# A change to a kernel

A Trainium2 kernel in raw Bass. Each change is traced through the code before it is run; then its result is given, and at the end why.

## The inputs

From the reference program:

~~~python
D_MODEL = 1024
BATCH = 1
SEQ = 256
DEPTH = 2
N_A_LAYERS = DEPTH // 2
N_B_LAYERS = DEPTH - N_A_LAYERS
N_DENSE = (DEPTH + 1) // 2
N_MOE = DEPTH // 2
CONV_K = 31
N_HEADS = 16
HEAD_DIM = D_MODEL // N_HEADS
MOBA_BLOCK = 256
MOBA_TOPK = 3
Q_CHUNK = 32
D_FF = ((8 * D_MODEL // 3 + 255) // 256) * 256
N_EXPERTS = 8
TOP_K_EXPERTS = 2
D_FF_EXPERT = 7 * D_MODEL // 2
ALPHA = (2.0 * DEPTH) ** 0.25
BETA = (8.0 * DEPTH) ** -0.25
LN_EPS = 1e-5
NEG_INF = -1e30
ADA_INIT = 0.5
DEPTH_2 = 1
CHUNK = 64
N_PREV_CHUNKS = 8
BAND = (N_PREV_CHUNKS + 1) * CHUNK
HEAD_DIM_2 = 64
N_HEADS_ATTN = 8
N_HEADS_RWKV = 8
D_ATTN = N_HEADS_ATTN * HEAD_DIM_2
D_RWKV = N_HEADS_RWKV * HEAD_DIM_2
REL_CLIP = 128
DECAY_LORA = 64
AAA_LORA = 64
MV_LORA = 32
GATE_LORA = 160
N_GROUPS = 4
EXPERTS_PER_GROUP = 8
N_EXPERTS_2 = N_GROUPS * EXPERTS_PER_GROUP
TOP_K_IN_GROUP = 2
D_EXPERT = 256
D_PLE = 256
DEEPNORM_ALPHA = (2 * DEPTH_2) ** 0.25
DEEPNORM_BETA = (8 * DEPTH_2) ** -0.25
Q0 = 0
def setup_inputs(seed=0):
    out = dict(first_inputs(seed))
    for name, value in second_inputs(seed + 1).items():
        if name != "x":
            out[name + "_2"] = value
    return out
def setup_inputs(seed=0):
    import zlib
    import numpy as np
    out = dict(_drawn_inputs(seed))
    spreads = {}
    factors = {'ada_b': 3.056,
     'conv_in_b': 4.486,
     'conv_dw_b': 4.397,
     'conv_norm_b': 5.362,
     'conv_out_b': 3.159,
     'kv_ada_b': 4.901,
     'router_b': 2.863,
     'rel_bias_2': 36.92,
     'decay_up_2': 7.658,
     'aaa_base_2': 6.919,
     'k_k_2': 54.183,
     'k_a_2': 8.0,
     'r_k_2': 3.43,
     'gn_g_2': 29.677,
     'gn_b_2': 38.956,
     'router_grp_bias_2': 8.0,
     'router_exp_bias_2': 21.713,
     'w_branch_attn_2': 2.682}
    for name, (base, spread) in spreads.items():
        noise = np.random.default_rng([zlib.crc32(name.encode()), seed]).standard_normal(out[name].shape)
        drawn = base * np.exp(spread * noise) if base else spread * noise
        out[name] = jnp.asarray(drawn.astype(out[name].dtype))
    for name, factor in factors.items():
        out[name] = (out[name] * factor).astype(out[name].dtype)
    return out
~~~

## The kernel

This version passes the check below. Parts that the changes do not touch are left out, as marked.

~~~python
import math
from contextlib import ExitStack
import concourse.bass as bass
from concourse import mybir
F32 = mybir.dt.float32
F32R = mybir.dt.float32r
I32 = mybir.dt.int32
ALU = mybir.AluOpType
ACT = mybir.ActivationFunctionType
AX = mybir.AxisListType.X
P = 128
UNIT = 2048
PE_BLOCKS = 3
SLOTS = 128
RAW, SPLIT = 6, 3
# ... lines 16 to 25 left out
            self.sems[name] = self.ctx.enter_context(self.nc.semaphore(name.replace(" ", "_")))
        return self.sems[name]
    def mark(self, label, sem, value):
        self.marks[label] = (sem, value)
    def at(self, label):
        if label not in self.marks and not self.known:
            return self.sem("stored"), 1
        sem, value = self.marks.get(label) or self.known[label]
        return self.sem(sem), value
class Engine:
    def __init__(self, tally, eng, name):
        self.t, self.eng, self.name = tally, eng, name
        self.stage = "start"
        self.last = None
    def tick(self, label=None):
        name = f"{self.name} {self.stage}"
        self.t.count[name] = self.t.count.get(name, 0) + 1
        self.last = (name, self.t.count[name])
        if label:
            self.t.mark(label, *self.last)
        return self.t.sem(name)
    def own(self):
        return self.t.sem(self.last[0]), self.last[1]
# ... lines 49 to 52 left out
        self.per = together * f // 512
# ... lines 54 to 61 left out
    at, n = {}, 0
# ... lines 63 to 68 left out
        at[name] = n
        n += rows
    return at, n
def block_pair(nc, A, out, known):
    D, S = 1024, A["x"].shape[1]
    KT, TT = D // P, S // P
    DEPTH = A["ada_w"].shape[0]
    ALPHA = (2.0 * DEPTH) ** 0.25
    HEADS, HEADS2, DA = 16, 8, 512
# ... lines 78 to 87 left out
    def add(key, w, c0, cols=256, kt=KT, split=True, r0=0):
        src = w[r0:r0 + kt * P, c0:c0 + cols].rearrange("(k p) n -> p k n", p=P)
        units.append((key, split, kt, cols, src))
# ... lines 91 to 106 left out
    late = [("ada", 1, j) for j in range(8)]
    def down(j):
        add(("ffn2", j), w2, 0, D, 2, r0=256 * j)
        for _ in range(3):
            if late:
                key = late.pop(0)
# ... lines 113 to 133 left out
    for n in range(m1.N):
        e, c = divmod(n, m1.per)
        for h in range(2):
            for what, c0 in ((0, 512 * c), (2, m1.f + 512 * c)):
                src = w13[e, 512 * h:512 * h + 512, c0:c0 + 512].rearrange("(k p) n -> p k n", p=P)
                moe_src[m1.first + m1.unit(n, what + h)] = [src[:, 2 * i:2 * i + 2, :] for i in range(2)]
            src = w2[e, 512 * c + 256 * h:512 * c + 256 * h + 256, :].rearrange("(k p) n -> p k n", p=P)
# ... lines 141 to 166 left out
    for n in range(m2.N):
        for h in range(2):
# ... lines 169 to 172 left out
            src = A["exp_down_2"][0][2 * n + h].rearrange("(k p) n -> p k n", p=P)
            moe_src[m2.first + m2.unit(n, 4 + h)] = [src[:, i:i + 1, :] for i in range(2)]
    for j in range(4):
        add(("pg", j), A["ple_gate_2"][0], 256 * j)
    add(("pp", 0), A["ple_proj_2"][0], 0, D, 2)
    at_unit = {u[0]: n for n, u in enumerate(units)}
    split_before = [0]
    for u in units:
        split_before.append(split_before[-1] + u[1])
    with ExitStack() as ctx:
# ... lines 183 to 188 stand in the diff
        bank = [ctx.enter_context(nc.psum_tensor(f"bank{i}", [P, 512], F32)) for i in range(8)]
        xT = sb("xT", [P, KT, S])
        arena = nc.sbuf_base
        Hh, Hl = sb("Hh", [P, KT, S], F32R), sb("Hl", [P, KT, S], F32R)
        g_at = nc.sbuf_base
        Gh, Gl = sb("Gh", [P, KT, S], F32R), sb("Gl", [P, KT, S], F32R)
        GhF = nc.alloc_sbuf_tensor_at("GhF", [P, KT, S], F32, offset=g_at)
        GlF = nc.alloc_sbuf_tensor_at("GlF", [P, KT, S], F32, offset=g_at + 4 * KT * S)
        tA, tB, tD, scr, tC = (sb(n, [P, KT, S]) for n in ("tA", "tB", "tD", "scr", "tC"))
        xg_hi = nc.alloc_sbuf_tensor_at("xg_hi", [P, 8, KT, P], F32R, offset=arena)
        xg_lo = nc.alloc_sbuf_tensor_at("xg_lo", [P, 8, KT, P], F32R, offset=arena + 4 * 8 * KT * P)
        cols = sb("cols", [P, KT, NROW])
        mods = sb("mods", [P, NV, KT])
        uT_at = nc.sbuf_base
        uT = sb("uT", [P, KT, PAD + S])
        psel = nc.alloc_sbuf_tensor_at("psel", [P, TT, 8 * P], F32R, offset=uT_at)
        gb = sb("gb", [P, KT])
        ident = sb("ident", [P, P])
        means = sb("means", [P, P])
# ... lines 208 to 213 stand in the diff
        fold = sb("fold", [P, len(FOLDS), 2, KT])
        alibi = sb("alibi", [P, 3 * P])
        pr = sb("pr", [P, 3, 3 * P])
# ... lines 217 to 219 left out
        before = sb("before", [P, P])
        slots = sb("slots", [P, 8 * P])
        part = sb("part", [P, 1])
        lower = sb("lower", [P, 8, 8])
        EM, GM = 32, 4
        pselT_at = nc.sbuf_base
# ... lines 226 to 231 stand in the diff
        RT = pr[:, :, :].rearrange("p a b -> p (a b)")[:, 0:12 * TT * EM].rearrange("p (r a e) -> p r a e", r=12, a=TT)
        m_iu = sb("m_iu", [P, P])[:, :]
        eLC = sb("eLC", [P, 4, 4])
# ... lines 235 to 237 left out
        mask = sb("mask", [P, 9, GM])
# ... lines 239 to 241 left out
        raw_landed = [ctx.enter_context(nc.semaphore(f"raw_landed{i}")) for i in range(RAW)]
        for i in range(RAW):
# ... lines 244 to 246 left out
        def weights(n):
            key, split, kt, c, _ = units[n]
            if split:
                s = split_before[n] % SPLIT
                return view(ring_hi, s, kt, c), view(ring_lo, s, kt, c)
# ... lines 252 to 258 stand in the diff
            b = GROUPS[group][i % len(GROUPS[group])]
            if T.occupant.get(b):
                pe.eng.wait_ge(*T.at("ev " + T.occupant[b]))
            T.occupant[b] = job
            T.banks[job] = b
            return bank[b]
        def ps(job):
            return bank[T.known.get("bank", {}).get(job, 0)]
# ... lines 267 to 280 left out
        flat = lambda t: t[:, :, :].rearrange("p a b -> p (a b)")
        uF = flat(uT)
        rel = prT[0:HEADS2, 0, :]
        du, gu1, gu2 = (flat(scr)[:, 512 * i:512 * i + 512] for i in range(3))
# ... lines 285 to 287 left out
        prF, prTF, sF, gF = flat(pr), flat(prT), flat(scr), flat(GhF)
        m_su, m_sl16, m_d16 = (alibi[:, P * i:P * i + P] for i in range(3))
        m_o32, m_o64, m_d64 = prF[:, 1024:1152], prTF[:, 1024:1152], uF[:, 2048:2176]
        four = lambda t: t.rearrange("p (i n) -> p i n", i=4)
        bc4 = lambda m: m.unsqueeze(1).to_broadcast([P, 4, P])
# ... lines 293 to 305 stand in the diff
        hid = [flat(tC)[:, 1024 + 512 * i:1536 + 512 * i] for i in range(2)]
        p_in = uF[:, 0:512].rearrange("p (a d) -> p a d", a=TT)
        cpad = scr[:, 0, :].rearrange("p (k m) -> p k m", k=KT)
        pairs = [(0, p) for p in range(12)] + [(2, p) for p in range(4)] + [(1, p) for p in range(12)]
        at_pair = {p: n for n, p in enumerate(pairs)}
# ... lines 311 to 314 left out
        def split_hi(act, upto):
            while nxt["act"] <= min(upto, len(units) - 1):
# ... lines 317 to 320 left out
                key, split, kt, c, _ = units[n]
# ... lines 322 to 327 left out
                nc.scalar.activation(ring_hi[:, i % SPLIT, 0:kt * c], ring_raw[:, n % RAW, 0:kt * c],
                                     ACT.Copy).then_inc(T.sem("hi_done"), 1)
        def split_lo(dve, upto):
            while nxt["dve"] <= min(upto, len(units) - 1):
# ... lines 332 to 335 left out
                key, split, kt, c, _ = units[n]
# ... lines 337 to 348 left out
        def attention(pe, name, heads, Q, K, V, between=None):
            mm = nc.tensor.matmul
            bank_o = {}
            for i in range(heads + 3):
                if i < heads:
# ... lines 354 to 359 left out
                    mm(b[:, P:3 * P], Q[r, k, P:S], K[r, k, :], start=True, stop=True).then_inc(pe.tick(f"mm {name} s {h}"), 1)
# ... lines 361 to 370 left out
                if i >= 3:
                    h = i - 3
                    k, r = h // 2, slice(64 * (h % 2), 64 * (h % 2) + 64)
                    if h % 2 == 0:
                        bank_o[k] = take(pe, f"{name} o {k}", "C")
# ... lines 376 to 378 left out
                    hs = slice(64 * h, 64 * h + 64)
                    mm(b[r, 0:S], V[:, 0, hs], prT[:, h % 3, 0:2 * P], start=True, stop=False,
                       skip_group_check=True)
                    mm(b[r, P:S], V[:, 1, hs], prT[:, h % 3, 2 * P:3 * P], start=False, stop=True,
                               skip_group_check=True).then_inc(pe.tick(f"mm {name} o {h}"), 1)
# ... lines 384 to 391 stand in the diff
            def each(n, one):
                def body(b):
                    for i in range(n):
                        last = one(b, i)
                    return last
                return body
            pe.eng.wait_ge(*T.at("lora landed"))
            for j in range(2):
# ... lines 400 to 404 left out
                def gate(b, i):
                    mm(b[:, i * S:(i + 1) * S], blk(gu1, i), tB[:, 5, :], start=True, stop=False)
                    return mm(b[:, i * S:(i + 1) * S], blk(gu2, i), tB[:, 6, :], start=False, stop=True)
                job(f"gg {j}", each(2, gate), ["sigmoid g"])
            pe.eng.wait_ge(*T.at("chunk masks"))
            for a in range(TT):
                job(f"vtok {a}", each(4, lambda b, i: nc.tensor.transpose(
                    b[:, i * P:(i + 1) * P], tB[:, i, a * P:(a + 1) * P], ident[:, :])), ["mix 7"])
            for name, tile, w in (("ss", lambda k: tC[:, k, :], "k squared"), ("rk", lambda k: tC[:, k, :], "r k")):
                for j in range(2):
# ... lines 415 to 499 stand in the diff
                                                                   tile(2 * j + i), start=True, stop=True)), [w])
        def rwkv_act(act):
# ... lines 502 to 504 left out
            run(tB[0:64, 7, :], tB[0:64, 4, :], ACT.Tanh).then_inc(act.tick("tanh w"), 1)
            run(tB[:, 5:7, :], tB[:, 5:7, :], ACT.Sigmoid).then_inc(act.tick("sigmoid g"), 1)
            for j in range(2):
# ... lines 508 to 516 left out
                run(gg[:, 2 * j:2 * j + 2, :], ps(f"gg {j}")[:, :].rearrange("p (k t) -> p k t", k=2),
                             ACT.Copy).then_inc(act.tick(f"ev gg {j}"), 1)
            T.mark("w a g", *act.last)
            for a in range(TT):
                act.eng.wait_ge(*T.at(f"mm vtok {a}"))
                run(Vtok[:, a, :], ps(f"vtok {a}")[:, :], ACT.Copy).then_inc(act.tick(f"ev vtok {a}"), 1)
# ... lines 523 to 530 left out
            run(GhF[:, 0:4, :], four(uF[:, 0:1024]), ACT.Exp).then_inc(act.tick(), 1)
            run(GhF[:, 4:8, :], four(uF[:, 0:1024]), ACT.Exp, scale=-1.0).then_inc(act.tick(), 1)
            run(four(uF[:, 1024:2048]), four(uF[:, 1024:2048]), ACT.Exp).then_inc(act.tick(), 1)
            ends = GhF[:, 0:4, :].rearrange("p k (c t) -> p k c t", t=64)[:, :, :, 63]
# ... lines 535 to 578 stand in the diff
                act.eng.wait_ge(*T.at(f"mm gv {j}"))
                run(GhF[:, 4 + 2 * j:6 + 2 * j, :], ps(f"gv {j}")[:, :].rearrange("p (k t) -> p k t", k=2),
# ... lines 581 to 583 left out
            run(Gh[:, 0:4, :], yT, ACT.Copy).then_inc(act.tick("Gh wb"), 1)
        def rwkv_dve(dve):
# ... lines 586 to 597 left out
            for k in range(4):
                for c in range(4):
                    cs = slice(64 * c, 64 * c + 64)
                    nc.vector.tensor_tensor_scan(uF[:, 256 * k + 64 * c:256 * k + 64 * c + 64],
                                                          ones[:, 0:64], tC[:, k, cs], 0.0, ALU.mult, ALU.add).then_inc(dve.tick(), 1)
# ... lines 603 to 628 left out
            tt(rt_, rt_, GhF[:, 0:4, :], ALU.mult).then_inc(dve.tick(), 1)
            tt(kt_, kt_, GhF[:, 4:8, :], ALU.mult).then_inc(dve.tick(), 1)
            tt(bt_, bt_, GhF[:, 4:8, :], ALU.mult).then_inc(dve.tick(), 1)
            stt(at_.rearrange("p k t -> p (k t)"), at_.rearrange("p k t -> p (k t)"), -1.0,
                         uF[:, 1024:2048], ALU.mult, ALU.mult).then_inc(dve.tick(), 1)
            T.mark("decayed", *dve.last)
            for j in range(2):
                s = slice(2 * j, 2 * j + 2)
                dve.eng.wait_ge(*T.at(f"mm rk {j}"))
# ... lines 638 to 698 stand in the diff
                dve.eng.wait_ge(*T.at("mm gm 1"))
                stt(o, ps(f"gm {j}")[:, :], -1.0 / 64, o, ALU.mult, ALU.add).then_inc(dve.tick(f"ev gm {j}"), 1)
# ... lines 701 to 704 left out
            tt(yT, yT, GhF[:, 4:8, :], ALU.mult).then_inc(dve.tick(), 1)
            dve.eng.wait_ge(*dve.own())
            for k in range(4):
                ts(yT[:, k, :], yT[:, k, :], col("gn_g_2", k), col("gn_b_2", k), ALU.mult, ALU.add).then_inc(dve.tick(), 1)
            dve.eng.wait_ge(*dve.own())
            tt(yT, yT, bonus, ALU.add).then_inc(dve.tick(), 1)
            dve.eng.wait_ge(*dve.own())
            tt(yT, yT, gg, ALU.mult).then_inc(dve.tick("y out"), 1)
            dve.eng.wait_ge(*T.at("Gh wb"))
            tt(Gh[:, 4:8, :], yT, Gh[:, 0:4, :].bitcast(F32), ALU.subtract).then_inc(dve.tick("Gl wb"), 1)
# ... lines 715 to 739 left out
        def moe_pe(pe, m, H):
            mm, eng, nm = nc.tensor.matmul, pe.eng, m.name
            U, SB = m.first, split_before[m.first]
            tok = [ring[:, (SB + 2) % SPLIT, :].rearrange("p (a d) -> p a d", a=TT) for ring in (ring_hi, ring_lo)]
# ... lines 744 to 903 left out
        def moe_act(act, m):
            run, eng, nm = nc.scalar.activation, act.eng, m.name
            U, SB = m.first, split_before[m.first]
# ... lines 907 to 985 left out
        def moe_dve(dve, m):
            tt, ts, stt = nc.vector.tensor_tensor, nc.vector.tensor_scalar, nc.vector.scalar_tensor_tensor
            eng, nm, E = dve.eng, m.name, m.E
            U, SB = m.first, split_before[m.first]
# ... lines 990 to 1275 left out
        tiles = lambda t, n: [t[:, P * i:P * i + P] for i in range(n)]
# ... lines 1277 to 1317 left out
        def softmax_exp(act, name, heads, dst, between=None):
# ... lines 1319 to 1380 left out
        def _(eng):
# ... lines 1382 to 1388 left out
            flat = lambda ap: ap
# ... lines 1390 to 1438 left out
            def spread():
                sp.eng.wait_ge(*T.at("m1 done"))
                sp.eng.wait_ge(*T.at("rel ready"))
                for h in range(HEADS2):
                    row = rel[h:h + 1, :]
                    src = bass.AP(row.tensor, row.offset + P - 1, [list(row.ap[0]), [-1, P], [1, S]])
                    small_load("bias landed", relb[:, h, :], src)
            def lora():
                sp.eng.wait_ge(*T.at("z ln3 7"))
# ... lines 1448 to 1450 left out
                sp.eng.wait_ge(*T.at("gu2 cleared"))
                small_load("lora landed", gu2[96:P, :], A["gate_up_2"][0, P:P + 32, :])
            for n, (key, split, kt, c, src) in enumerate(units):
# ... lines 1454 to 1461 left out
                if key == ("rw", 7):
                    lora()
                if key == ("gb", 0):
                    sp.eng.wait_ge(*T.at("m1 done"))
                    small_load("m2 router landed", rw[:, :, 0:32], A["router_exp_2"][0].rearrange("(k p) n -> p k n", p=P))
                    small_load("m2 router landed", rw[:, :, 32:36], A["router_grp_2"][0].rearrange("(k p) n -> p k n", p=P))
                    small_load("m2 router landed", rbias[:, 0:32], A["router_exp_bias_2"].to_broadcast([P, 32]))
                    small_load("m2 router landed", rbias[:, 32:36], A["router_grp_bias_2"].to_broadcast([P, 4]))
# ... lines 1470 to 1475 stand in the diff
                        sp.eng.wait_ge(T.sem("hi_done"), split_before[m] + 1)
                        sp.eng.wait_ge(T.sem("lo_done"), split_before[m] + 1)
                    else:
                        sp.eng.wait_ge(T.sem("unit_done"), m + 1)
                if src is None:
                    for h in range(2):
                        part = moe_src[n][h]
                        dst = ring_raw[:, n % RAW, 1024 * h:1024 * h + 1024]
                        if len(part.shape) == 3:
                            dst = dst.rearrange("p (k n) -> p k n", k=part.shape[1])
                        eng.dma_start(dst, part).then_inc(raw_landed[n % RAW], 16)
                    continue
                dst = view(ring_raw, n % RAW, kt, c)
                half = kt // 2
                for h in range(2):
                    eng.dma_start(dst[:, h * half:(h + 1) * half, :], src[:, h * half:(h + 1) * half, :])\
                       .then_inc(raw_landed[n % RAW], 16)
            y = tB[:, :, :].rearrange("p (a k) t -> p a (k t)", a=TT)
            for a in range(TT):
                sp.eng.wait_ge(*T.at(f"out {a}"))
# ... lines 1496 to 1498 left out
        def _(eng):
# ... lines 1500 to 2348 left out
        A = {name: nc.dram_tensor(f"in_{name}", arrays[f"in_{name}"].shape,
                                  _mybir.dt.from_np(arrays[f"in_{name}"].dtype), kind="ExternalInput").ap()
             for name in _INS}
        out = nc.dram_tensor("out_0", inputs["x"].shape, _mybir.dt.float32, kind="ExternalOutput").ap()
        return nc, block_pair(nc, A, out, known)
    _, known = program({})
    nc, _ = program(known)
    r = _run(nc, [arrays], core_ids=[0])
    return r.results[0]["out_0"]
~~~

## The check

Each version is built for the chip and then run in the instruction-level simulator with its race detector on. The run must end, and the outputs must be finite and agree with the reference within bounds. A version can fail by a data race, a semaphore race, a deadlock, NaN or inf, wrong values, a read of memory that it has not written, or a refusal by the build. The simulator fills memory that was never written with NaN and refuses most reads of bytes that still belong to an earlier tile.

## Change 1, to the kernel above

~~~diff
--- before.py
+++ after.py
@@ -183,6 +183,7 @@
         T = Tally(nc, ctx, known)
         def sb(name, shape, dt=F32):
             return ctx.enter_context(nc.sbuf_tensor(name, shape, dt))
+        raw_at = -(-nc.sbuf_base // 32) * 32
         ring_raw = sb("ring_raw", [P, RAW, UNIT])
         ring_hi = sb("ring_hi", [P, SPLIT, UNIT], F32R)
         ring_lo = sb("ring_lo", [P, SPLIT, UNIT], F32R)
@@ -208,6 +209,7 @@
         mh_at = nc.sbuf_base
         mh = sb("mh", [P, 8, P], F32R)
         stat = nc.alloc_sbuf_tensor_at("stat", [P, 2, S], F32, offset=mh_at)
+        turn2 = nc.alloc_sbuf_tensor_at("turn2", [P, 512], F32, offset=mh_at + 2048)
         eps = sb("eps", [P, 2])
         warm = sb("warm", [P, 1])
         FOLDS = {"ffnin": (0, 0, 4, 3), "kv": (1, 2, 1, 0), "q": (1, 1, 1, 0), "m1": (2, 1, 4, 3)}
@@ -226,6 +228,11 @@
         pselT = sb("pselT", [P, 8, S], F32R)
         convd = nc.alloc_sbuf_tensor_at("convd", [P, KT, S], F32, offset=pselT_at)
         relb = nc.alloc_sbuf_tensor_at("relb", [P, HEADS2, S], F32, offset=pselT_at)
+        held = {k: raw_at + 4 * UNIT * (at_unit[("w_out", k)] % RAW) for k in range(2)}
+        XA2 = nc.alloc_sbuf_tensor_at("XA2", [P, HEADS2, P], F32, offset=held[0])
+        ZV2 = nc.alloc_sbuf_tensor_at("ZV2", [P, 512], F32, offset=held[0] + 4096)
+        ArbT2 = nc.alloc_sbuf_tensor_at("ArbT2", [P, HEADS2, P], F32, offset=held[1])
+        ArkT2 = nc.alloc_sbuf_tensor_at("ArkT2", [P, HEADS2, P], F32, offset=held[1] + 4096)
         first_slot = {m.name: sb(f"first_slot_{m.name}", [P, m.E]) for m in (m1, m2)}
         rw = sb("rw", [P, KT, EM + GM])
         rbias = sb("rbias", [P, EM + GM])
@@ -252,7 +259,8 @@
             return view(ring_raw, n % RAW, kt, c), None
         def landed(e, n):
             e.eng.wait_ge(T.sem(f"raw_landed {n % RAW}"), 32 * (n // RAW + 1))
-        GROUPS = {"A": [0, 1, 2, 3], "B": [4, 5], "C": [6, 7], "D": [4, 5, 6, 7]}
+        GROUPS = {"A": [0, 1, 2, 3], "B": [4, 5], "C": [6, 7], "D": [4, 5, 6, 7],
+                  "q0": [0, 1, 2], "q1": [3, 4, 5], "state": [7], "y": [6]}
         def take(pe, job, group="A"):
             i = T.rot.get(group, 0)
             T.rot[group] = i + 1
@@ -293,13 +301,18 @@
         rt_, kt_, bt_, at_ = tA[:, 0:4, :], tA[:, 4:8, :], tC[:, 4:8, :], tD[:, 0:4, :]
         bonus, gg = tC[:, 0:4, :], tD[:, 4:8, :]
         Vtok = tB[:, 4:8, :].rearrange("p (a k) t -> p a (k t)", a=TT)
-        XA = flat(tB)[:, 0:1024].rearrange("p (h t) -> p h t", h=HEADS2)
-        ArbT = uF[:, 0:1024].rearrange("p (h t) -> p h t", h=HEADS2)
-        ArkT = uF[:, 1024:2048].rearrange("p (h t) -> p h t", h=HEADS2)
-        mS, mAt, mSt = (prF[:, 0:512], prTF[:, 0:512]), prF[:, 512:1024], prTF[:, 512:1024]
-        mT = stat[:, :, :].rearrange("p a b -> p (a b)")
-        ktok, btok, ZV, Pm = (gF[:, 512 * i:512 * i + 512] for i in range(4))
-        U, Sbd = sF[:, 0:512], sF[:, 512:1024]
+        by_h = lambda t: t.rearrange("p (h t) -> p h t", h=HEADS2)
+        ktok, btok, ZV1, Pm = (gF[:, 512 * i:512 * i + 512] for i in range(4))
+        XA = by_h(flat(tB)[:, 0:1024]), XA2[:, :, :]
+        ArbT = by_h(uF[:, 0:1024]), ArbT2[:, :, :]
+        ArkT = by_h(uF[:, 1024:2048]), ArkT2[:, :, :]
+        ZV = ZV1, ZV2[:, :]
+        rF = flat(relb)
+        mS = (prF[:, 0:512], prTF[:, 0:512]), (rF[:, 0:512], rF[:, 512:1024])
+        mAt = prF[:, 512:1024], rF[:, 1024:1536]
+        mSt = prTF[:, 512:1024], rF[:, 1536:2048]
+        mT = stat[:, :, :].rearrange("p a b -> p (a b)"), turn2[:, :]
+        U, Sc = sF[:, 0:512], sF[:, 512:768].rearrange("p (i v) -> p i v", i=4)
         yT = scr[:, 4:8, :]
         mh_hi, mh_lo = mh[:, 0:4, :], mh[:, 4:8, :]
         gate_act = [flat(tC)[:, 512 * i:512 * i + 512] for i in range(2)]
@@ -384,8 +397,8 @@
         def rwkv_pe(pe):
             mm = nc.tensor.matmul
             pe.stage = "rwkv"
-            def job(name, body, waits=()):
-                b = take(pe, name)
+            def job(name, body, waits=(), group="A"):
+                b = take(pe, name, group)
                 for label in waits:
                     pe.eng.wait_ge(*T.at(label))
                 body(b).then_inc(pe.tick("mm " + name), 1)
@@ -415,85 +428,180 @@
                     job(f"{name} {j}", each(2, lambda b, i: mm(b[:, i * S:(i + 1) * S], m_d64,
                                                                    tile(2 * j + i), start=True, stop=True)), [w])
             pe.eng.wait_ge(*T.at("decayed"))
-            for a in range(TT):
+            f4 = lambda t: (lambda i: t[:, i * P:(i + 1) * P])
+            def prod(l, rr):
+                return each(4, lambda b, i: mm(b[:, i * P:(i + 1) * P], l(i), rr(i), start=True, stop=True))
+            def tok(a):
                 cs = slice(a * P, (a + 1) * P)
-                for name, src in (("ktok", kt_), ("btok", bt_)):
+                for q, (name, src) in enumerate((("ktok", kt_), ("btok", bt_))):
                     job(f"{name} {a}", each(4, lambda b, i: nc.tensor.transpose(
-                        b[:, i * P:(i + 1) * P], src[:, i, cs], ident[:, :])))
+                        b[:, i * P:(i + 1) * P], src[:, i, cs], ident[:, :])), group=f"q{q}")
+            def outer(a, q, name, l, rr):
+                r, cs = slice(64 * q, 64 * q + 64), slice(a * P, (a + 1) * P)
+                job(f"{name} {a} {q}", each(4, lambda b, i: mm(b[:, i * P:(i + 1) * P], l[r, i, cs], rr[r, i, cs],
+                                                               start=True, stop=True)), group=f"q{q}")
+            def strict(a, q):
+                outer(a, q, "At", bt_, at_)
+                outer(a, q, "A", at_, bt_)
+                outer(a, q, "Mak", kt_, at_)
+            def squares(a, q):
+                n = f"{a} {q}"
+                pe.eng.wait_ge(*T.at(f"TX {n} 0"))
+                job(f"S2 {n} 0", prod(f4(mSt[q]), f4(mS[q][0])), group=f"q{q}")
+                job(f"S2t {n} 0", prod(f4(mS[q][0]), f4(mSt[q])), group=f"q{q}")
+            def zv(a, q):
+                n = f"{a} {q}"
+                pe.eng.wait_ge(*T.at(f"Mak {n}"))
+                pe.eng.wait_ge(*T.at("Vtok"))
+                job(f"ZV {n}", each(4, lambda b, i: mm(
+                    b[:, i * 64:i * 64 + 64], mS[q][1][:, i * P:(i + 1) * P],
+                    Vtok[:, a, 128 * i + 64 * q:128 * i + 64 * q + 64], start=True, stop=True)), group=f"q{q}")
+            def reads(a, q):
+                outer(a, q, "Arb", bt_, rt_)
+                outer(a, q, "Ark", kt_, rt_)
+            def level(a, q, lev):
+                n = f"{a} {q}"
+                pe.eng.wait_ge(*T.at(f"S2 {n} {lev}"))
+                power = mS[q][(lev + 1) % 2]
+                if lev < 2:
+                    job(f"S2 {n} {lev + 1}", prod(f4(mSt[q]), f4(power)), group=f"q{q}")
+                if lev < 1:
+                    job(f"S2t {n} {lev + 1}", prod(f4(power), f4(mSt[q])), group=f"q{q}")
+                pe.eng.wait_ge(*T.at(f"TX {n} {lev}"))
+                job(f"XS {n} {lev}", prod(f4(power), lambda i: XA[a][:, 2 * i + q, :]), group=f"q{q}")
+            def turn_x(a, q, o):
+                n = f"{a} {q}"
+                pe.eng.wait_ge(*T.at(f"TX {n} {3 + o}"))
+                job(f"TR {n} {o}", each(4, lambda b, i: nc.tensor.transpose(
+                    b[:, i * P:(i + 1) * P], XA[a][:, 2 * i + q, :], ident[:, :])), group=f"q{q}")
+            def joined(a, q, o):
+                n = f"{a} {q}"
+                pe.eng.wait_ge(*T.at(f"off {n} {o}"))
+                pe.eng.wait_ge(*T.at(f"ev TR {n} {o}"))
+                job(f"Q {n} {o}", prod(f4(mSt[q]), f4(mT[q])), group=f"q{q}")
+            def joined_x(a, q, o):
+                n = f"{a} {q}"
+                pe.eng.wait_ge(*T.at(f"ev Q {n} {o}"))
+                job(f"XQ {n} {o}", prod(f4(mS[q][0]), lambda i: XA[a][:, 2 * i + q, :]), group=f"q{q}")
+            by_chunk = lambda c: (slice(64 * (c % 2), 64 * (c % 2) + 64), slice(64 * c, 64 * c + 64))
+            of_head = lambda h: (slice(64 * (h % 2), 64 * (h % 2) + 64), h // 2, slice(64 * h, 64 * h + 64))
+            def state_p(c):
+                b0, t64 = by_chunk(c)
+                pe.eng.wait_ge(*T.at(f"S {c}"))
+                def body(b, h):
+                    r, i, hs = of_head(h)
+                    return mm(b[b0, hs], at_[r, i, t64], Sc[r, i, :], start=True, stop=True)
+                job(f"P {c}", each(8, body), group="state")
+            def state_u(c):
+                b0, _ = by_chunk(c)
+                a = c // 2
+                if c % 2 == 0:
+                    for q in range(2):
+                        pe.eng.wait_ge(*T.at(f"TX {a} {q} 5"))
+                        pe.eng.wait_ge(*T.at(f"ev ZV {a} {q}"))
+                if c:
+                    pe.eng.wait_ge(*T.at(f"P {c}"))
+                src = Pm if c else ZV[0]
+                job(f"U {c}", each(8, lambda b, h: mm(b[b0, 64 * h:64 * h + 64], XA[a][b0, h, b0],
+                                                      src[b0, 64 * h:64 * h + 64], start=True, stop=True)), group="state")
+            def state_s(c):
+                b0, _ = by_chunk(c)
+                a = c // 2
+                pe.eng.wait_ge(*T.at(f"U {c}"))
+                pe.eng.wait_ge(*T.at(f"tok {a}"))
+                def body(b, h):
+                    r, i, hs = of_head(h)
+                    o = b[r, 64 * i:64 * i + 64]
+                    mm(o, ktok[b0, hs], Vtok[b0, a, hs], start=True, stop=False, skip_group_check=True)
+                    return mm(o, btok[b0, hs], U[b0, hs], start=False, stop=True, skip_group_check=True)
+                job(f"S {c}", each(8, body), group="state")
+            def out_block(a, h):
+                return ps_y[a][64 * (h % 2):64 * (h % 2) + 64, (h // 2) * P:(h // 2 + 1) * P]
+            ps_y = {}
+            def y_v(a):
+                ps_y[a] = take(pe, f"ys {a}", "y")
                 for q in range(2):
-                    r = slice(64 * q, 64 * q + 64)
-                    n = f"{a} {q}"
-                    def outer(l, rr):
-                        return each(4, lambda b, i: mm(b[:, i * P:(i + 1) * P], l[r, i, cs], rr[r, i, cs],
-                                                       start=True, stop=True))
-                    job(f"A {n}", outer(at_, bt_))
-                    job(f"At {n}", outer(bt_, at_))
-                    job(f"Mak {n}", outer(kt_, at_))
-                    X = lambda i: XA[:, 2 * i + q, :]
-                    def prod(l, rr):
-                        return each(4, lambda b, i: mm(b[:, i * P:(i + 1) * P], l(i), rr(i), start=True, stop=True))
-                    f4 = lambda t: (lambda i: t[:, i * P:(i + 1) * P])
-                    pe.eng.wait_ge(*T.at(f"TX {n} 0"))
-                    job(f"S2 {n} 0", prod(f4(mSt), f4(mS[0])))
-                    job(f"S2t {n} 0", prod(f4(mS[0]), f4(mSt)))
-                    pe.eng.wait_ge(*T.at(f"Mak {n}"))
-                    pe.eng.wait_ge(*T.at("Vtok"))
-                    job(f"ZV {n}", each(4, lambda b, i: mm(
-                        b[:, i * 64:i * 64 + 64], mS[1][:, i * P:(i + 1) * P],
-                        Vtok[:, a, 128 * i + 64 * q:128 * i + 64 * q + 64], start=True, stop=True)))
-                    job(f"Arb {n}", outer(bt_, rt_))
-                    job(f"Ark {n}", outer(kt_, rt_))
-                    for lev in range(3):
-                        pe.eng.wait_ge(*T.at(f"S2 {n} {lev}"))
-                        power = mS[(lev + 1) % 2]
-                        if lev < 2:
-                            job(f"S2 {n} {lev + 1}", prod(f4(mSt), f4(power)))
-                        if lev < 1:
-                            job(f"S2t {n} {lev + 1}", prod(f4(power), f4(mSt)))
-                        pe.eng.wait_ge(*T.at(f"TX {n} {lev}"))
-                        job(f"XS {n} {lev}", prod(f4(power), X))
-                    for o in range(2):
-                        pe.eng.wait_ge(*T.at(f"TX {n} {3 + o}"))
-                        job(f"TR {n} {o}", each(4, lambda b, i: nc.tensor.transpose(
-                            b[:, i * P:(i + 1) * P], X(i), ident[:, :])))
-                        pe.eng.wait_ge(*T.at(f"off {n} {o}"))
-                        pe.eng.wait_ge(*T.at(f"ev TR {n} {o}"))
-                        job(f"Q {n} {o}", prod(f4(mSt), f4(mT)))
-                        pe.eng.wait_ge(*T.at(f"ev Q {n} {o}"))
-                        job(f"XQ {n} {o}", prod(f4(mS[0]), X))
-                    pe.eng.wait_ge(*T.at(f"TX {n} 5"))
-                ys = take(pe, f"ys {a}", "C")
-                for cc in range(2):
-                    c = 2 * a + cc
-                    b0 = slice(64 * cc, 64 * cc + 64)
-                    t64 = slice(a * P + 64 * cc, a * P + 64 * cc + 64)
-                    pe.eng.wait_ge(*T.at(f"S {c}"))
-                    job(f"P {c}", each(4, lambda b, i: mm(b[b0, i * P:(i + 1) * P], at_[:, i, t64],
-                                                              Sbd[:, i * P:(i + 1) * P], start=True, stop=True)))
-                    for i in range(4):
-                        last = mm(ys[:, i * P + 64 * cc:i * P + 64 * cc + 64], Sbd[:, i * P:(i + 1) * P],
-                                  rt_[:, i, t64], start=True, stop=True)
-                    last.then_inc(pe.tick(f"mm ys {a}"), 1)
-                    pe.eng.wait_ge(*T.at(f"P {c}"))
-                    job(f"U {c}", each(8, lambda b, h: mm(b[b0, 64 * h:64 * h + 64], XA[b0, h, b0],
-                                                              Pm[b0, 64 * h:64 * h + 64], start=True, stop=True)))
-                    pe.eng.wait_ge(*T.at(f"U {c}"))
-                    pe.eng.wait_ge(*T.at(f"tok {a}"))
-                    def state(b, i):
-                        ks = slice(i * P, (i + 1) * P)
-                        mm(b[:, ks], ktok[b0, ks], Vtok[b0, a, ks], start=True, stop=False)
-                        return mm(b[:, ks], btok[b0, ks], U[b0, ks], start=False, stop=True)
-                    if c < 3:
-                        job(f"S {c}", each(4, state))
-                yu = take(pe, f"yu {a}", "B")
-                pe.eng.wait_ge(*T.at(f"Ark {a} 1"))
-                pe.eng.wait_ge(*T.at(f"Arb {a} 1"))
+                    pe.eng.wait_ge(*T.at(f"Ark {a} {q}"))
                 for h in range(HEADS2):
-                    o = yu[64 * (h % 2):64 * (h % 2) + 64, (h // 2) * P:(h // 2 + 1) * P]
-                    hs = slice(64 * h, 64 * h + 64)
-                    mm(o, U[:, hs], ArbT[:, h, :], start=True, stop=False, skip_group_check=True)
-                    last = mm(o, Vtok[:, a, hs], ArkT[:, h, :], start=False, stop=True, skip_group_check=True)
+                    mm(out_block(a, h), Vtok[:, a, 64 * h:64 * h + 64], ArkT[a][:, h, :], start=True, stop=False,
+                       skip_group_check=True)
+            def y_s(c):
+                _, t64 = by_chunk(c)
+                a = c // 2
+                pe.eng.wait_ge(*T.at(f"S {c}"))
+                for h in range(HEADS2):
+                    r, i, _ = of_head(h)
+                    o = ps_y[a][r, i * P + 64 * (c % 2):i * P + 64 * (c % 2) + 64]
+                    mm(o, Sc[r, i, :], rt_[r, i, t64], start=False, stop=False,
+                       skip_group_check=True).then_inc(pe.tick(f"mm ys {c}"), 1)
+            def y_u(a):
+                for q in range(2):
+                    pe.eng.wait_ge(*T.at(f"Arb {a} {q}"))
+                pe.eng.wait_ge(*T.at(f"U {2 * a + 1}"))
+                for h in range(HEADS2):
+                    last = mm(out_block(a, h), U[:, 64 * h:64 * h + 64], ArbT[a][:, h, :], start=False, stop=True,
+                              skip_group_check=True)
                 last.then_inc(pe.tick(f"mm yu {a}"), 1)
+            tok(0)
+            strict(0, 0)
+            strict(0, 1)
+            squares(0, 0)
+            zv(0, 0)
+            squares(0, 1)
+            zv(0, 1)
+            reads(0, 0)
+            reads(0, 1)
+            for lev in range(3):
+                level(0, 0, lev)
+                level(0, 1, lev)
+            for o in range(2):
+                for step in (turn_x, joined, joined_x):
+                    step(0, 0, o)
+                    step(0, 1, o)
+            strict(1, 0)
+            state_u(0)
+            strict(1, 1)
+            squares(1, 0)
+            zv(1, 0)
+            state_s(0)
+            squares(1, 1)
+            zv(1, 1)
+            reads(1, 0)
+            state_p(1)
+            reads(1, 1)
+            level(1, 0, 0)
+            state_u(1)
+            level(1, 1, 0)
+            level(1, 0, 1)
+            state_s(1)
+            level(1, 1, 1)
+            level(1, 0, 2)
+            level(1, 1, 2)
+            y_v(0)
+            y_s(1)
+            turn_x(1, 0, 0)
+            turn_x(1, 1, 0)
+            y_u(0)
+            joined(1, 0, 0)
+            joined(1, 1, 0)
+            tok(1)
+            joined_x(1, 0, 0)
+            joined_x(1, 1, 0)
+            state_p(2)
+            turn_x(1, 0, 1)
+            turn_x(1, 1, 1)
+            y_v(1)
+            joined(1, 0, 1)
+            joined(1, 1, 1)
+            y_s(2)
+            joined_x(1, 0, 1)
+            joined_x(1, 1, 1)
+            state_u(2)
+            state_s(2)
+            state_p(3)
+            y_s(3)
+            state_u(3)
+            y_u(1)
             for name, tile, w in (("gm", lambda k: yT[:, k, :], "y 1"), ("gv", lambda k: GhF[:, k, :], "y squared")):
                 for j in range(2):
                     job(f"{name} {j}", each(2, lambda b, i: mm(b[:, i * S:(i + 1) * S], m_d64,
@@ -535,44 +643,71 @@
             act.eng.wait_ge(*act.own())
             run(eLC[:, :, :], ends, ACT.Copy).then_inc(act.tick("exps"), 1)
             act.eng.wait_ge(*T.at("decayed"))
-            for a in range(TT):
+            def tok(a):
                 for name, dst in (("ktok", ktok), ("btok", btok)):
                     act.eng.wait_ge(*T.at(f"mm {name} {a}"))
                     if a:
                         act.eng.wait_ge(*T.at("mm S 1"))
-                        act.eng.wait_ge(*T.at(f"mm ys {0}"))
                     run(dst, ps(f"{name} {a}")[:, :], ACT.Copy).then_inc(act.tick(f"ev {name} {a}"), 1)
                 T.mark(f"tok {a}", *act.last)
+            def zv(a, q):
+                n = f"{a} {q}"
+                act.eng.wait_ge(*T.at(f"mm ZV {n}"))
+                dst = ZV[a].rearrange("p (i q v) -> p i q v", i=4, q=2)[:, :, q, :]
+                run(dst, ps(f"ZV {n}")[:, 0:256].rearrange("p (i v) -> p i v", i=4), ACT.Copy)\
+                    .then_inc(act.tick(f"ev ZV {n}"), 1)
+            def square(a, q, lev):
+                n = f"{a} {q}"
+                act.eng.wait_ge(*T.at(f"mm S2 {n} {lev}"))
+                run(mS[q][(lev + 1) % 2], ps(f"S2 {n} {lev}")[:, :], ACT.Copy)\
+                    .then_inc(act.tick(f"ev S2 {n} {lev}"), 1)
+                if lev < 2:
+                    act.eng.wait_ge(*T.at(f"mm S2t {n} {lev}"))
+                    run(mSt[q], ps(f"S2t {n} {lev}")[:, :], ACT.Copy).then_inc(act.tick(f"ev S2t {n} {lev}"), 1)
+                T.mark(f"S2 {n} {lev}", *act.last)
+            def turn_x(a, q, o):
+                n = f"{a} {q}"
+                act.eng.wait_ge(*T.at(f"mm TR {n} {o}"))
+                run(mT[q], ps(f"TR {n} {o}")[:, :], ACT.Copy).then_inc(act.tick(f"ev TR {n} {o}"), 1)
+            def joined(a, q, o):
+                n = f"{a} {q}"
+                act.eng.wait_ge(*T.at(f"mm Q {n} {o}"))
+                run(mS[q][0], ps(f"Q {n} {o}")[:, :], ACT.Copy).then_inc(act.tick(f"ev Q {n} {o}"), 1)
+            def state_u(c):
+                b0 = slice(64 * (c % 2), 64 * (c % 2) + 64)
+                act.eng.wait_ge(*T.at(f"mm U {c}"))
+                if c == 2:
+                    act.eng.wait_ge(*T.at("mm yu 0"))
+                run(U[b0, :], ps(f"U {c}")[b0, :], ACT.Copy).then_inc(act.tick(f"ev U {c}"), 1)
+                T.mark(f"U {c}", *act.last)
+            def y_out(a):
+                act.eng.wait_ge(*T.at(f"mm yu {a}"))
+                run(yT[:, :, a * P:(a + 1) * P], four(ps(f"ys {a}")[:, :]), ACT.Copy).then_inc(act.tick(f"ev ys {a}"), 1)
+                T.mark(f"y {a}", *act.last)
+            tok(0)
+            for a in range(TT):
+                if a:
+                    state_u(0)
                 for q in range(2):
-                    n = f"{a} {q}"
-                    act.eng.wait_ge(*T.at(f"mm ZV {n}"))
-                    zv = ZV.rearrange("p (i q v) -> p i q v", i=4, q=2)[:, :, q, :]
-                    if a and q == 0:
-                        act.eng.wait_ge(*T.at("P 1"))
-                    run(zv, ps(f"ZV {n}")[:, 0:256].rearrange("p (i v) -> p i v", i=4), ACT.Copy).then_inc(act.tick(f"ev ZV {n}"), 1)
-                    for lev in range(3):
-                        last = f"S2t {n} {lev}" if lev < 2 else f"S2 {n} {lev}"
-                        act.eng.wait_ge(*T.at("mm " + last))
-                        run(mS[(lev + 1) % 2], ps(f"S2 {n} {lev}")[:, :], ACT.Copy)\
-                            .then_inc(act.tick(f"ev S2 {n} {lev}"), 1)
-                        if lev < 2:
-                            run(mSt, ps(f"S2t {n} {lev}")[:, :], ACT.Copy).then_inc(act.tick(f"ev S2t {n} {lev}"), 1)
-                        T.mark(f"S2 {n} {lev}", *act.last)
-                    for o in range(2):
-                        act.eng.wait_ge(*T.at(f"mm TR {n} {o}"))
-                        run(mT, ps(f"TR {n} {o}")[:, :], ACT.Copy).then_inc(act.tick(f"ev TR {n} {o}"), 1)
-                        act.eng.wait_ge(*T.at(f"mm Q {n} {o}"))
-                        run(mS[0], ps(f"Q {n} {o}")[:, :], ACT.Copy).then_inc(act.tick(f"ev Q {n} {o}"), 1)
-                for cc in range(2):
-                    c = 2 * a + cc
-                    b0 = slice(64 * cc, 64 * cc + 64)
-                    act.eng.wait_ge(*T.at(f"mm U {c}"))
-                    if a:
-                        act.eng.wait_ge(*T.at("mm yu 0"))
-                    run(U[b0, :], ps(f"U {c}")[b0, :], ACT.Copy).then_inc(act.tick(f"ev U {c}"), 1)
-                    T.mark(f"U {c}", *act.last)
-                act.eng.wait_ge(*T.at(f"mm ys {a}"))
-                run(yT[:, :, a * P:(a + 1) * P], four(ps(f"ys {a}")[:, :]), ACT.Copy).then_inc(act.tick(f"ev ys {a}"), 1)
+                    zv(a, q)
+                    square(a, q, 0)
+                square(a, 0, 1)
+                if a:
+                    state_u(1)
+                square(a, 1, 1)
+                square(a, 0, 2)
+                square(a, 1, 2)
+                for o in range(2):
+                    turn_x(a, 0, o)
+                    turn_x(a, 1, o)
+                    joined(a, 0, o)
+                    joined(a, 1, o)
+                    if a and o == 0:
+                        tok(1)
+                        y_out(0)
+            state_u(2)
+            state_u(3)
+            y_out(1)
             act.eng.wait_ge(*T.at("y centred"))
             run(GhF[:, 0:4, :], yT, ACT.Square).then_inc(act.tick("y squared"), 1)
             for j in range(2):
@@ -638,61 +773,74 @@
                 dve.eng.wait_ge(*T.at("mm rk 1"))
                 tt(tC[:, s, :], tB[:, s, :], ps(f"rk {j}")[:, :].rearrange("p (k t) -> p k t", k=2),
                             ALU.mult).then_inc(dve.tick(f"ev rk {j}"), 1)
-            nc.vector.memset(Sbd, 0.0).then_inc(dve.tick("S 0"), 1)
+            nc.vector.memset(Sc, 0.0).then_inc(dve.tick("S 0"), 1)
             dve.eng.wait_ge(*T.at("chunk masks"))
             dve.eng.wait_ge(*T.at("ev vtok 1"))
+            by_head = lambda t, q: t.rearrange("p (i q) t -> p i q t", q=2)[:, :, q, :]
+            def masked(a, q, job, dst, mask):
+                n = f"{job} {a} {q}"
+                dve.eng.wait_ge(*T.at("mm " + n))
+                tt(dst, four(ps(n)[:, :]), bc4(mask), ALU.mult).then_inc(dve.tick("ev " + n), 1)
+                T.mark(n, *dve.last)
+            def strict(a, q):
+                masked(a, q, "At", four(mAt[q]), m_su)
+                dve.eng.wait_ge(*dve.own())
+                tt(four(mSt[q]), four(mAt[q]), bc4(m_d16), ALU.mult).then_inc(dve.tick(), 1)
+                masked(a, q, "A", four(mS[q][0]), m_sl16)
+                dve.eng.wait_ge(*dve.own())
+                tt(by_head(XA[a], q), four(mSt[q]), bc4(ident[:, :]), ALU.add).then_inc(dve.tick(f"TX {a} {q} 0"), 1)
+                masked(a, q, "Mak", four(mS[q][1]), m_su)
+            def reads(a, q):
+                masked(a, q, "Arb", by_head(ArbT[a], q), m_iu)
+                masked(a, q, "Ark", by_head(ArkT[a], q), m_iu)
+            def add(a, q, job, mark):
+                x = by_head(XA[a], q)
+                dve.eng.wait_ge(*T.at("mm " + job))
+                tt(x, x, four(ps(job)[:, :]), ALU.add).then_inc(dve.tick("ev " + job), 1)
+                T.mark(f"TX {a} {q} {mark}", *dve.last)
+            def off(a, q, o):
+                tt(four(mSt[q]), four(mAt[q]), bc4((m_o32, m_o64)[o]), ALU.mult).then_inc(dve.tick(f"off {a} {q} {o}"), 1)
+            def state_p(c):
+                b0 = slice(64 * (c % 2), 64 * (c % 2) + 64)
+                dve.eng.wait_ge(*T.at(f"mm P {c}"))
+                for q in range(2):
+                    dve.eng.wait_ge(*T.at(f"ev ZV {c // 2} {q}"))
+                tt(Pm[b0, :], ps(f"P {c}")[b0, :], ZV[c // 2][b0, :], ALU.add).then_inc(dve.tick(f"ev P {c}"), 1)
+                T.mark(f"P {c}", *dve.last)
+            def state_s(c):
+                dve.eng.wait_ge(*T.at(f"mm S {c}"))
+                if c:
+                    dve.eng.wait_ge(*T.at(f"mm ys {c}"))
+                tt(Sc, Sc, four(ps(f"S {c}")[:, 0:256]), ALU.add).then_inc(dve.tick(f"ev S {c}"), 1)
+                dve.eng.wait_ge(*dve.own())
+                tt(Sc, Sc, eLC[:, :, c].unsqueeze(2).to_broadcast([P, 4, 64]),
+                            ALU.mult).then_inc(dve.tick(f"S {c + 1}"), 1)
             for a in range(TT):
+                strict(a, 0)
+                strict(a, 1)
+                if a:
+                    state_s(0)
+                reads(a, 0)
+                if a:
+                    state_p(1)
+                reads(a, 1)
+                for lev in range(2):
+                    add(a, 0, f"XS {a} 0 {lev}", lev + 1)
+                    add(a, 1, f"XS {a} 1 {lev}", lev + 1)
                 for q in range(2):
-                    n = f"{a} {q}"
-                    def masked(job, dst, mask, waits=()):
-                        dve.eng.wait_ge(*T.at("mm " + job))
-                        for label in waits:
-                            dve.eng.wait_ge(*T.at(label))
-                        tt(dst, four(ps(job)[:, :]), bc4(mask), ALU.mult).then_inc(dve.tick("ev " + job), 1)
-                        T.mark(job, *dve.last)
-                    by_head = lambda t: t.rearrange("p (i q) t -> p i q t", q=2)[:, :, q, :]
-                    masked(f"A {n}", four(mS[0]), m_sl16)
-                    masked(f"At {n}", four(mAt), m_su)
-                    masked(f"Mak {n}", four(mS[1]), m_su)
-                    dve.eng.wait_ge(*T.at(f"At {n}"))
-                    tt(four(mSt), four(mAt), bc4(m_d16), ALU.mult).then_inc(dve.tick(), 1)
-                    dve.eng.wait_ge(*dve.own())
-                    if a:
-                        dve.eng.wait_ge(*T.at("mm U 1"))
-                    tt(by_head(XA), four(mSt), bc4(ident[:, :]), ALU.add).then_inc(dve.tick(f"TX {n} 0"), 1)
-                    late = ["mm yu 0"] if a else []
-                    masked(f"Arb {n}", by_head(ArbT), m_iu, late)
-                    masked(f"Ark {n}", by_head(ArkT), m_iu)
-                    def add(job):
-                        dve.eng.wait_ge(*T.at("mm " + job))
-                        tt(by_head(XA), by_head(XA), four(ps(job)[:, :]), ALU.add).then_inc(dve.tick("ev " + job), 1)
-                    for lev in range(3):
-                        add(f"XS {n} {lev}")
-                        T.mark(f"TX {n} {lev + 1}", *dve.last)
-                    for o, mk in enumerate((m_o32, m_o64)):
-                        tt(four(mSt), four(mAt), bc4(mk), ALU.mult).then_inc(dve.tick(f"off {n} {o}"), 1)
-                        add(f"XQ {n} {o}")
-                        T.mark(f"TX {n} {4 + o}", *dve.last)
-                for cc in range(2):
-                    c = 2 * a + cc
-                    b0 = slice(64 * cc, 64 * cc + 64)
-                    dve.eng.wait_ge(*T.at(f"mm P {c}"))
-                    dve.eng.wait_ge(*T.at(f"ev ZV {a} 1"))
-                    tt(Pm[b0, :], ps(f"P {c}")[b0, :], ZV[b0, :], ALU.add).then_inc(dve.tick(f"ev P {c}"), 1)
-                    T.mark(f"P {c}", *dve.last)
-                    if c < 3:
-                        dve.eng.wait_ge(*T.at(f"mm S {c}"))
-                        tt(Sbd, Sbd, ps(f"S {c}")[:, :], ALU.add).then_inc(dve.tick(f"ev S {c}"), 1)
-                        dve.eng.wait_ge(*dve.own())
-                        tt(four(Sbd), four(Sbd), bc4(m_d64), ALU.mult).then_inc(dve.tick(), 1)
-                        dve.eng.wait_ge(*dve.own())
-                        tt(four(Sbd), four(Sbd), eLC[:, :, c].unsqueeze(2).to_broadcast([P, 4, P]),
-                                    ALU.mult).then_inc(dve.tick(f"S {c + 1}"), 1)
-                dve.eng.wait_ge(*T.at(f"ev ys {a}"))
-                dve.eng.wait_ge(*T.at(f"mm yu {a}"))
-                o = yT[:, :, a * P:(a + 1) * P]
-                tt(o, o, four(ps(f"yu {a}")[:, :]), ALU.add).then_inc(dve.tick(f"ev yu {a}"), 1)
-                T.mark(f"y {a}", *dve.last)
+                    add(a, q, f"XS {a} {q} 2", 3)
+                    off(a, q, 0)
+                if a:
+                    state_s(1)
+                for o in range(2):
+                    for q in range(2):
+                        add(a, q, f"XQ {a} {q} {o}", 4 + o)
+                        if o == 0:
+                            off(a, q, 1)
+                    if a and o == 0:
+                        state_p(2)
+            state_s(2)
+            state_p(3)
             for j in range(2):
                 o = yT[:, 2 * j:2 * j + 2, :].rearrange("p k t -> p (k t)")
                 dve.eng.wait_ge(*T.at(f"mm gm {j}"))
@@ -1470,6 +1618,8 @@
                 if key == ("pg", 0):
                     sp.eng.wait_ge(*T.at("m2 psel read"))
                     small_load("p landed", p_in, A["p_2"][0, 0].rearrange("(a p) d -> p a d", p=P))
+                if key == ("w_out", 0):
+                    sp.eng.wait_ge(*T.at("mm yu 1"))
                 if n >= RAW:
                     m = n - RAW
                     if units[m][1]:
~~~

### Trace

1. Hunks in order.
 - `raw_at` records the base of `ring_raw`.
 - `turn2` [P,512] is placed at `mh_at + 2048`.
 - `XA2`, `ZV2`, `ArbT2`, `ArkT2` are laid over the raw slots of `w_out` 0 and 1.
 - New bank groups: q0 = 0-2, q1 = 3-5, state = 7, y = 6.
 - Views: `relb` is reused for q=1 masks and powers. `Sbd` becomes a compact `Sc` [P,4,64].
 - `rwkv_pe` is rewritten with both halves q interleaved. The outputs `ys` and `yu` merge into one accumulation in bank 6.
 - `rwkv_act` and `rwkv_dve` are re-ordered. Most of their waits on the previous a are dropped, and the y evacuation is now all on the scalar engine.
 - The sync queue waits `mm yu 1` before loading `w_out` 0.

2. Sizes. `mh` is 8*128*4 = 4096 bytes, `stat` takes 2*256*4 = 2048, and `turn2` takes 512*4 = 2048 from offset 2048, so it fits exactly. `XA2` is 8*128*4 = 4096 and `ZV2` is 2048, inside a slot of 8192; `ArbT2` plus `ArkT2` is 8192. `relb` holds 2048 floats per partition, and the views of `rF` use 0 to 2048. No new space is taken.

3. Does a DMA overwrite the held slots too early? Slot `at_unit[("w_out", k)] % RAW` is next loaded by `w_out` k, and the queue first waits `mm yu 1`. The last PE readers (U 3, yu 1) come at or before that tick; the VectorE read of `ZV2` in `state_p(3)` precedes P 3, which U 3 waits for. That closes the far end. The near end depends on when the earlier occupant is split, and that call is in omitted lines; it stays open. Whether the second attention has finished with `relb` is likewise in omitted lines.

4. Bank rotation, q0: ktok→0, At→1, A→2, Mak→0, S2→1, S2t→2, ZV→0, Arb→1, Ark→2. VectorE evacuates At, A, Mak in that order, and ScalarE evacuates ZV, S2, S2t. Arb waits `ev S2`, which ScalarE reaches after `mm ZV`, issued before Arb. Middle trip, chunk 1: PE issues `state_u(0)` after `strict(1,0)`; ScalarE runs `state_u(0)` first in a=1; VectorE's `state_s(0)` follows `strict(1,1)`, matching PE. `state_p(2)` waits "S 2", ticked by `state_s(1)`, which needs `mm ys 1`, issued earlier. Last trip: P 3 waits "S 3", which needs `mm ys 2`, also issued earlier. `y_v(1)` waits `ev ys 0`, which `y_out(0)` gives after `tok(1)`, whose transposes are already issued. No cycle appears.

5. Removed wait: P 0 once waited "S 0", ordering the memset before the add into the state. Now `state_p(0)` does not exist. Does `tt(Sc, Sc, ...)` in `state_s(0)` follow the memset? `strict(0,0)` runs `dve.eng.wait_ge(*dve.own())`, whose count on the same semaphore includes the memset's earlier tick. Closed.

6. State buffers. ScalarE `state_u(2)` waits `mm yu 0`, so U is not overwritten under `y_u(0)`. `tok(1)` waits `mm S 1`, so `ktok` and `btok` are free. `state_s(c)` for c≥1 waits `mm ys c`, and S c comes after P c on PE, so `Sc` has no live reader. In `state_s(c)` on PE each o gets start then its mate at once, so another head's clear comes only after that pair is complete.

7. `state_p`: lhs rows r alternate between 0-63 and 64-127, while the output is always partitions b0 of bank 7. The Trainium skill's PSUM page says two TensorE writes from different row tiles into one bank × quadrant can collide. The printed matmuls are on one engine in program order, so no semaphore race follows by itself; whether the check models row-tile collisions is not settled by these lines. This remains a possible second fault.

8. The y accumulation. `y_v(a)` takes bank 6 and, for h = 0..7, writes `out_block(a, h)` with `start=True, stop=False`. Block h sits at partitions 64*(h%2).. and columns (h//2)*128... Heads 0, 2, 4, 6 share partitions 0-63 (two quadrants) and the same 2 KiB bank, at columns 0, 128, 256, 384. Is the partial sum of head 0 still marked when its next matmul arrives?

9. The Trainium skill's PSUM page states that a first matmul clears the written bits over the whole 2 KiB bank on every quadrant it writes, leaving the data. By hand on partitions 0-63: h=0 sets columns 0-127; h=2 clears the bank and sets 128-255; h=4 clears and sets 256-383; h=6 clears and sets 384-511. After the loop only columns 384-511 are marked. Partitions 64-127 go the same way with h = 1, 3, 5, 7, so only heads 6 and 7 stay marked.

10. The followers. For a=0 only `y_s(1)` runs, with `start=False`. Head 0 writes columns 64-127: the bits are clear, so it overwrites the Vtok·ArkT product. Then `y_u(0)` runs with `start=False` over columns 0-127: in 0-63 the bits are clear and U·ArbT replaces the product; in 64-127 the bits were set by `y_s(1)`, so it adds to the state term alone. For a=1, `y_s(2)` and `y_s(3)` replace the two halves and `y_u(1)` adds. Heads 0-5 lose Vtok·ArkT on all 256 tokens; heads 6 and 7 keep it.

11. Does an earlier line protect this? `skip_group_check=True` only suppresses the check. The removed code paired each `start=True` with its `start=False` on the same o before the next head's start, so no open group was cleared. The new code leaves eight groups open, four per quadrant. Nothing zeroes or reseeds the bank.

12. Consequences. The bytes are written, so no NaN arises. `y_out` copies all 512 columns to `yT`. Then comes the group norm, with gain `gn_g_2` scaled by 29.677, so a missing main term changes the normalised shape as well as the scale. The kept bonus term does not restore it.

13. Remaining order. The gm products wait "y 1", marked by ScalarE after `ev ys 1`; `ev ys 0` is earlier on the same semaphore. VectorE then waits `mm gm 1` before touching `yT`. That part holds.

14. Weighing: the lost Vtok·ArkT product for six of eight heads is certain on every schedule and raises no error by itself. The row-tile overlap in `state_p` and the unseen reuse of `relb` and the raw slots are only possible. The forecast is a run that ends with finite but wrong output.

Verdict before the run: it gives wrong values (chance of passing: 6 in 100).

### Result

The version failed with a data race.

~~~text
PsumBankConflict: PSUM bank conflict (core 0): PE WRITE(bank7) and the earlier PE WRITE(bank7) both use PSUM bank 7, partitions 64-95, and nothing orders them: the earlier instruction is PE instruction #9603 and engine PE is only synchronized with PE instructions through #9582. PSUM collision: two Tensor Engine matmuls from different row tiles (stationary operands at SBUF partitions 0 and 64, tiling mode 64x64) write the same PSUM bank quadrant (partitions 64-127 and 64-127) without ordering. The PE array runs different row tiles of one tiling mode concurrently; on trn2 this is NRT error 1004 (PSUM_COLLISION) at 4 or more fp32 columns per matmul and silently wrong sums at 1-2 columns.
Prior Instruction I-14410 :  PE Matmult wait:S[dve_rwkv]>=86 out=[dt.float32@bank7_set+32768:[[512, 64], [1, 64]]] in=[dt.float32@scr_set+512:[[2048, 64], [1, 64]], dt.float32@tD_set+64:[[2048, 64], [1, 64]]] start_tensor_calc=True stop_tensor_calc=True tile_size=(64, 64) tile_position=(0, 64) 
Current Instruction I-14411 :  PE Matmult out=[dt.float32@bank7_set+32832:[[512, 64], [1, 64]]] in=[dt.float32@scr_set+131584:[[2048, 64], [1, 64]], dt.float32@tD_set+131136:[[2048, 64], [1, 64]]] start_tensor_calc=True stop_tensor_calc=True tile_size=(64, 64) tile_position=(64, 64) 
~~~

## Trying a fix

Step 7 found this: `state_p` alternates row tiles 0 and 64 on `b0` of bank 7, as I-14410 and I-14411 show. Each row tile's heads need a completed wait between them. Steps 8 to 10's clearing in `y_v` is mended too: only heads 0 and 1 may start.

~~~diff
--- before.py
+++ after.py
@@ -489,8 +489,14 @@
                 b0, t64 = by_chunk(c)
                 pe.eng.wait_ge(*T.at(f"S {c}"))
-                def body(b, h):
-                    r, i, hs = of_head(h)
-                    return mm(b[b0, hs], at_[r, i, t64], Sc[r, i, :], start=True, stop=True)
-                job(f"P {c}", each(8, body), group="state")
+                def body(b):
+                    for q in range(2):
+                        for k in range(4):
+                            r, i, hs = of_head(2 * k + q)
+                            last = mm(b[b0, hs], at_[r, i, t64], Sc[r, i, :], start=True, stop=True)
+                        if q == 0:
+                            last.then_inc(pe.tick(), 1)
+                            pe.eng.wait_ge(*pe.own())
+                    return last
+                job(f"P {c}", body, group="state")
             def state_u(c):
                 b0, _ = by_chunk(c)
@@ -524,5 +530,5 @@
                     pe.eng.wait_ge(*T.at(f"Ark {a} {q}"))
                 for h in range(HEADS2):
-                    mm(out_block(a, h), Vtok[:, a, 64 * h:64 * h + 64], ArkT[a][:, h, :], start=True, stop=False,
+                    mm(out_block(a, h), Vtok[:, a, 64 * h:64 * h + 64], ArkT[a][:, h, :], start=h < 2, stop=False,
                        skip_group_check=True)
             def y_s(c):
~~~

The tensor engine now waits for the even heads of each P before row tile 64 writes, so both groups are ordered. In bank 6, heads 0 and 1 clear their own partition halves once; later heads overwrite clear columns and the followers add. The extra tick shifts counts, which both builds recount. Reuse of the raw slots, `relb` and the upper half of `mh` rests on left-out lines and could still show a hidden fault. Chance of passing: 77 in 100.

The patched version passed the check.

The run confirms that the patched version passes; it was not run on a chip. The completed wait between even and odd heads cures the collision in `state_p` and gives up the overlap of the two row tiles there. The compact state and the interleaving stay. The `start=h < 2` hunk follows the zero-region rule, but no run left it out, so that it was needed rests on that rule and not on a run. No further place to mend shows in the printed lines.

## Why change 1 failed

The deciding rule is in the message and the Trainium skill's PSUM page: software must order different row tiles of one tiling mode that write one bank × quadrant. Before the change, `at_[:, i, t64]` met the block-diagonal `Sbd` over all 128 rows, so P had no second row tile. A chip would be harmed: that page gives an error at 4 or more fp32 columns, and each of these writes has 64.

The trace in hindsight. Step 7 found the right lines and rule, then set them aside: "on one engine in program order, so no semaphore race follows by itself; whether the check models row-tile collisions is not settled". It took program order on one engine as a reason to doubt a race. The PSUM page it cited says that software must order different row tiles, and the check runs with its race detector on and fails a version by a data race. Step 14 then called this only possible and ranked it below the lost product.

The finding of steps 8 to 12 stands by the zero-region rule, but its wrong values were never seen in a run, since the race stopped the first one.

To carry over. When a full-row matmul is split into half-row matmuls, write down each one's stationary start partition, output quadrant and bank; different row tiles of one tiling mode in the same bank × quadrant need ordering or separate banks, and program order on TensorE does not supply it.
